# Mixer output projection: split-precision products and the residual add that consumes them, on TensorE and VectorE

A Trainium2 kernel in raw Bass, reviewed for correctness before it was run.

## The reference

~~~python
import math
import jax, jax.numpy as jnp
from jax import lax
import numpy as np
D_MODEL = 1024
BATCH = 1
SEQ = 256
DEPTH = 2
HEAD_DIM = 64
CHUNK = 64
Q_BLOCK = 128
N_HEADS_A = 8
N_HEADS_B = 8
N_HEADS_C = 8
N_HEADS_D = 8
N_KV_D = 2
LEFT_CHUNKS_C = 8
REL_CLIP = 128
WINDOW_D = 128
WINDOW_CHUNKS_D = WINDOW_D // CHUNK
D_FF = 2816
D_PLE = 256
EPS = 1e-6
NEG = -1e30
A_W = N_HEADS_A * HEAD_DIM
B_W = N_HEADS_B * HEAD_DIM
C_W = N_HEADS_C * HEAD_DIM
D_W = N_HEADS_D * HEAD_DIM
KV_W = N_KV_D * HEAD_DIM
MIX_EVEN = A_W + B_W
MIX_ODD = C_W + D_W
IN_EVEN = 3 * A_W + N_HEADS_A + 3 * B_W
IN_ODD = 3 * C_W + D_W + 2 * KV_W
kernel_name = 'hybrid_streaming_fox_sb_chunk_swa'
def rmsnorm(x, g):
    xf = x.astype(jnp.float32)
    y = xf * lax.rsqrt(jnp.mean(xf * xf, axis=-1, keepdims=True) + EPS)
    return (y * g.astype(jnp.float32)).astype(x.dtype)
def swiglu(x, w_gu, w_down):
    g, u = jnp.split(x @ w_gu, 2, axis=-1)
    return (jax.nn.silu(g) * u) @ w_down
def split_cols(t, sizes):
    return jnp.split(t, [int(c) for c in np.cumsum(sizes)[:-1]], axis=-1)
def heads(t, n):
    b, s, _ = t.shape
    return t.reshape(b, s, n, HEAD_DIM).transpose(0, 2, 1, 3)
def unheads(t):
    b, n, s, hd = t.shape
    return t.transpose(0, 2, 1, 3).reshape(b, s, n * hd)
def forgetting_attention(q, k, v, f_logit, b_f):
    b, h, s, hd = q.shape
    nb = s // Q_BLOCK
    log_f = jax.nn.log_sigmoid(f_logit.astype(jnp.float32) + b_f.astype(jnp.float32))
    F = jnp.cumsum(log_f, axis=1).transpose(0, 2, 1)
    qb = q.reshape(b, h, nb, Q_BLOCK, hd).transpose(2, 0, 1, 3, 4)
    Fq = F.reshape(b, h, nb, Q_BLOCK).transpose(2, 0, 1, 3)
    kpos = jnp.arange(s)
    scale = HEAD_DIM ** -0.5
    def block(args):
        qi, Fi, bi = args
        qpos = bi * Q_BLOCK + jnp.arange(Q_BLOCK)
        logits = (jnp.einsum('bhqd,bhkd->bhqk', qi, k).astype(jnp.float32) * scale
                  + Fi[..., None] - F[:, :, None, :])
        logits = jnp.where(kpos[None, :] <= qpos[:, None], logits, NEG)
        w = jax.nn.softmax(logits, axis=-1)
        return jnp.einsum('bhqk,bhkd->bhqd', w.astype(v.dtype), v)
    out = lax.map(block, (qb, Fq, jnp.arange(nb)))
    return out.transpose(1, 2, 0, 3, 4).reshape(b, h, s, hd)
def stick_breaking_attention(q, k, v):
    b, h, s, hd = q.shape
    nb = s // Q_BLOCK
    qb = q.reshape(b, h, nb, Q_BLOCK, hd).transpose(2, 0, 1, 3, 4)
    kpos = jnp.arange(s)
    scale = HEAD_DIM ** -0.5
    def block(args):
        qi, bi = args
        qpos = bi * Q_BLOCK + jnp.arange(Q_BLOCK)
        z = jnp.einsum('bhqd,bhkd->bhqk', qi, k).astype(jnp.float32) * scale
        strict = kpos[None, :] < qpos[:, None]
        log_1m = jnp.where(strict, jax.nn.log_sigmoid(-z), 0.0)
        incl = lax.cumsum(log_1m, axis=3, reverse=True)
        excl = jnp.concatenate([incl[..., 1:], jnp.zeros_like(incl[..., :1])], axis=-1)
        a = jnp.where(strict, jnp.exp(jax.nn.log_sigmoid(z) + excl), 0.0)
        return jnp.einsum('bhqk,bhkd->bhqd', a.astype(v.dtype), v)
    out = lax.map(block, (qb, jnp.arange(nb)))
    return out.transpose(1, 2, 0, 3, 4).reshape(b, h, s, hd)
def chunk_band(t, n_left):
    b, h, s, hd = t.shape
    nc = s // CHUNK
    tp = jnp.pad(t.reshape(b, h, nc, CHUNK, hd), ((0, 0), (0, 0), (n_left, 0), (0, 0), (0, 0)))
    band = jnp.stack([tp[:, :, o:o + nc] for o in range(n_left + 1)], axis=3)
    return band.reshape(b, h, nc, (n_left + 1) * CHUNK, hd)
def band_geometry(nc, n_left):
    band = (n_left + 1) * CHUNK
    m = jnp.arange(band)
    rel = n_left * CHUNK + jnp.arange(CHUNK)[:, None] - m[None, :]
    valid = ((jnp.arange(nc)[:, None] - n_left) * CHUNK + m[None, :]) >= 0
    return rel, valid
def chunked_relbias_attention(q, k, v, rel_table):
    b, h, s, hd = q.shape
    nc = s // CHUNK
    qc = q.reshape(b, h, nc, CHUNK, hd)
    kb = chunk_band(k, LEFT_CHUNKS_C)
    vb = chunk_band(v, LEFT_CHUNKS_C)
    rel, valid = band_geometry(nc, LEFT_CHUNKS_C)
    bias = rel_table.astype(jnp.float32)[:, jnp.clip(rel, -REL_CLIP, REL_CLIP) + REL_CLIP]
    logits = (jnp.einsum('bhcqd,bhckd->bhcqk', qc, kb).astype(jnp.float32) * HEAD_DIM ** -0.5
              + bias[:, None])
    logits = jnp.where(valid[:, None, :], logits, NEG)
    w = jax.nn.softmax(logits, axis=-1)
    return jnp.einsum('bhcqk,bhckd->bhcqd', w.astype(v.dtype), vb).reshape(b, h, s, hd)
def sliding_window_gqa(q, k, v, sink):
    b, hq, s, hd = q.shape
    hkv = k.shape[1]
    g = hq // hkv
    nc = s // CHUNK
    qc = q.reshape(b, hkv, g, nc, CHUNK, hd)
    kb = chunk_band(k, WINDOW_CHUNKS_D - 1)
    vb = chunk_band(v, WINDOW_CHUNKS_D - 1)
    rel, valid = band_geometry(nc, WINDOW_CHUNKS_D - 1)
    slopes = jnp.exp2(-8.0 * jnp.arange(1, hq + 1, dtype=jnp.float32) / hq)
    alibi = (-slopes[:, None, None] * jnp.abs(rel).astype(jnp.float32)).reshape(hkv, g, 1, CHUNK, -1)
    logits = (jnp.einsum('bkgcqd,bkcmd->bkgcqm', qc, kb).astype(jnp.float32) * HEAD_DIM ** -0.5
              + alibi)
    logits = jnp.where(valid[:, None, :], logits, NEG)
    sink_l = jnp.broadcast_to(sink.astype(jnp.float32).reshape(hkv, g, 1, 1, 1), logits.shape[:-1] + (1,))
    w = jax.nn.softmax(jnp.concatenate([logits, sink_l], axis=-1), axis=-1)[..., :-1]
    return jnp.einsum('bkgcqm,bkcmd->bkgcqd', w.astype(v.dtype), vb).reshape(b, hq, s, hd)
def even_mixer(h, w_in, b_f, w_out):
    qa, ka, va, fa, qb, kb, vb = split_cols(h @ w_in, [A_W, A_W, A_W, N_HEADS_A, B_W, B_W, B_W])
    oa = forgetting_attention(heads(qa, N_HEADS_A), heads(ka, N_HEADS_A), heads(va, N_HEADS_A), fa, b_f)
    ob = stick_breaking_attention(heads(qb, N_HEADS_B), heads(kb, N_HEADS_B), heads(vb, N_HEADS_B))
    return jnp.concatenate([unheads(oa), unheads(ob)], axis=-1) @ w_out
def odd_mixer(h, w_in, rel_table, sink, w_out):
    qc, kc, vc, qd, kd, vd = split_cols(h @ w_in, [C_W, C_W, C_W, D_W, KV_W, KV_W])
    oc = chunked_relbias_attention(heads(qc, N_HEADS_C), heads(kc, N_HEADS_C), heads(vc, N_HEADS_C), rel_table)
    od = sliding_window_gqa(heads(qd, N_HEADS_D), heads(kd, N_KV_D), heads(vd, N_KV_D), sink)
    return jnp.concatenate([unheads(oc), unheads(od)], axis=-1) @ w_out
def setup_inputs(seed: int = 0) -> dict:
    key = jax.random.key(seed)
    ks = jax.random.split(key, 24)
    f32 = jnp.float32
    ne = (DEPTH + 1) // 2
    no = DEPTH // 2
    def w(k, shape, fan_in):
        return jax.random.normal(k, shape, f32) * fan_in ** -0.5
    def gain(k, shape):
        return 1.0 + 0.01 * jax.random.normal(k, shape, f32)
    return {
        'x': jax.random.normal(ks[0], (BATCH, SEQ, D_MODEL), f32),
        'p': jax.random.normal(ks[1], (DEPTH, BATCH, SEQ, D_PLE), f32),
        'ln_ffn1': gain(ks[2], (DEPTH, D_MODEL)),
        'w_ffn1_gu': w(ks[3], (DEPTH, D_MODEL, 2 * D_FF), D_MODEL),
        'w_ffn1_down': w(ks[4], (DEPTH, D_FF, D_MODEL), D_FF),
        'ln_mix': gain(ks[5], (DEPTH, D_MODEL)),
        'w_in_even': w(ks[6], (ne, D_MODEL, IN_EVEN), D_MODEL),
        'b_forget': 1.0 + 5.0 * jax.random.uniform(ks[7], (ne, N_HEADS_A), f32),
        'w_out_even': w(ks[8], (ne, MIX_EVEN, D_MODEL), MIX_EVEN),
        'w_in_odd': w(ks[9], (no, D_MODEL, IN_ODD), D_MODEL),
        'rel_bias': 0.1 * jax.random.normal(ks[10], (no, N_HEADS_C, 2 * REL_CLIP + 1), f32),
        'sinks': 0.5 * jax.random.normal(ks[11], (no, N_HEADS_D), f32),
        'w_out_odd': w(ks[12], (no, MIX_ODD, D_MODEL), MIX_ODD),
        'ln_ffn2': gain(ks[13], (DEPTH, D_MODEL)),
        'w_ffn2_gu': w(ks[14], (DEPTH, D_MODEL, 2 * D_FF), D_MODEL),
        'w_ffn2_down': w(ks[15], (DEPTH, D_FF, D_MODEL), D_FF),
        'ln_ple': gain(ks[16], (DEPTH, D_MODEL)),
        'w_ple_gate': w(ks[17], (DEPTH, D_MODEL, D_MODEL), D_MODEL),
        'w_ple_proj': w(ks[18], (DEPTH, D_PLE, D_MODEL), D_PLE),
        'ln_final': gain(ks[19], (D_MODEL,)),
    }
def reference(x, p, ln_ffn1, w_ffn1_gu, w_ffn1_down, ln_mix, w_in_even, b_forget, w_out_even,
              w_in_odd, rel_bias, sinks, w_out_odd, ln_ffn2, w_ffn2_gu, w_ffn2_down,
              ln_ple, w_ple_gate, w_ple_proj, ln_final):
    for i in range(DEPTH):
        j = i // 2
        x = x + 0.5 * swiglu(rmsnorm(x, ln_ffn1[i]), w_ffn1_gu[i], w_ffn1_down[i])
        h = rmsnorm(x, ln_mix[i])
        if i % 2 == 0:
            x = x + even_mixer(h, w_in_even[j], b_forget[j], w_out_even[j])
        else:
            x = x + odd_mixer(h, w_in_odd[j], rel_bias[j], sinks[j], w_out_odd[j])
        x = x + 0.5 * swiglu(rmsnorm(x, ln_ffn2[i]), w_ffn2_gu[i], w_ffn2_down[i])
        gate = jax.nn.sigmoid(rmsnorm(x, ln_ple[i]) @ w_ple_gate[i])
        x = x + gate * (p[i] @ w_ple_proj[i])
    return rmsnorm(x, ln_final)
_drawn_inputs = setup_inputs
def setup_inputs(seed=0):
    import zlib
    import numpy as np
    out = dict(_drawn_inputs(seed))
    spreads = {}
    factors = {'ln_ffn1': 8.0,
     'ln_mix': 8.0,
     'rel_bias': 31.774,
     'sinks': 7.806,
     'ln_ffn2': 8.0,
     'ln_ple': 64.0,
     'ln_final': 32.215}
    for name, (base, spread) in spreads.items():
        noise = np.random.default_rng([zlib.crc32(name.encode()), seed]).standard_normal(out[name].shape)
        drawn = base * np.exp(spread * noise) if base else spread * noise
        out[name] = __import__('jax').numpy.asarray(drawn.astype(out[name].dtype))
    for name, factor in factors.items():
        out[name] = (out[name] * factor).astype(out[name].dtype)
    return out
~~~

## The kernel before

This version passed the check below.

Parts that the change does not touch are left out, as marked.

~~~python
from contextlib import ExitStack
import concourse.bass as bass
from concourse import mybir
ALU = mybir.AluOpType
ACT = mybir.ActivationFunctionType
AX_X = mybir.AxisListType.X
F32 = mybir.dt.float32
F32R = mybir.dt.float32r
BF16 = mybir.dt.bfloat16
I32 = mybir.dt.int32
P = 128
D_MODEL, SEQ, D_FF, D_PLE, DEPTH = 1024, 256, 2816, 256, 2
HD = 64
HEADS = 8
GROUP_W = HEADS * HD
CHUNK = 64
REL_CLIP = 128
KD = D_MODEL // P
KF = D_FF // P
KPLE = D_PLE // P
TOK = SEQ // P
EPS = 1e-6
BIG = 1e30
RING = 4
CH = KD * 256
CH_DOWN = (KF // 2) * P
LOGITS = 3 * P
MAGIC = 0x5F3759DF
NO_SIGN = 0x7FFFFFFF
SCALE = HD ** -0.5
# ... lines 31 to 71 left out
PLE_TILES = [("p", m) for m in range(KD)] + [("g", m) for m in range(KD)]
# ... lines 73 to 96 left out
def trunk(nc, x, p, ln_ffn1, w_ffn1_gu, w_ffn1_down, ln_mix, w_in_even, b_forget, w_out_even, w_in_odd,
# ... lines 98 to 108 left out
    rel_scratch = nc.dram_tensor("rel_scratch", [HEADS, 3 * P], F32)
    with ExitStack() as ctx:
        def sb(name, shape, dt):
            return ctx.enter_context(nc.sbuf_tensor(name, shape, dt))
        def sem(name):
            return ctx.enter_context(nc.semaphore(name))
        xT = sb("xT", [P, KD, SEQ], F32)
        xsA = sb("xsA", [P, KD, 2, SEQ], F32R)
        raw = sb("raw", [P, RING, CH], F32)
        wsp = sb("wsp", [P, RING, 2, CH], F32R)
        with ExitStack() as region:
            osp = region.enter_context(nc.sbuf_tensor("osp", [P, KD, 2, SEQ], F32R))
            qT = region.enter_context(nc.sbuf_tensor("qT", [P, 8, SEQ], F32))
            kT = region.enter_context(nc.sbuf_tensor("kT", [P, 8, SEQ], F32))
            vN = region.enter_context(nc.sbuf_tensor("vN", [P, TOK, 2 * GROUP_W], F32))
        with ExitStack() as region:
            hankel = region.enter_context(nc.sbuf_tensor("hankel", [P, HEADS, 257], F32))
        with ExitStack() as region:
            xin = region.enter_context(nc.sbuf_tensor("xin", [P, TOK, D_MODEL], F32))
            gin = region.enter_context(nc.sbuf_tensor("gin", [P, P], F32))
            proj = region.enter_context(nc.sbuf_tensor("proj", [P, KD, SEQ], F32))
            yT = region.enter_context(nc.sbuf_tensor("yT", [P, KD, SEQ], F32))
            yN = region.enter_context(nc.sbuf_tensor("yN", [P, TOK, D_MODEL], F32))
            rel_sb = region.enter_context(nc.sbuf_tensor("rel_sb", [HEADS, 3 * P], F32))
        hff = sb("hff", [P, KF, 2, SEQ], F32R)
        with ExitStack() as region:
            xsB = region.enter_context(nc.sbuf_tensor("xsB", [P, KD, 2, SEQ], F32R))
        with ExitStack() as region:
            pin = region.enter_context(nc.sbuf_tensor("pin", [P, TOK, D_PLE], F32))
            region.enter_context(nc.sbuf_tensor("pin_pad", [P, 6 * 2 * SEQ - TOK * D_PLE], F32))
            psp = region.enter_context(nc.sbuf_tensor("psp", [P, KPLE, 2, SEQ], F32R))
# ... lines 140 to 155 left out
        hidden = sb("hidden", [P, SEQ], F32)
        tile_s = sb("tile_s", [P, SEQ], F32)
        sq = sb("sq", [P, 2, SEQ], F32)
        cross = sq
# ... lines 160 to 178 left out
        ps = ctx.enter_context(nc.psum_tensor("ps", [P, 8, 512], F32))
        BANK_S, BANK_PT, BANK_F = 4, 6, 7
        BANK_O = (3, 7)
        BANK_COL, BANK_ROW = 7, 6
# ... lines 183 to 192 left out
        gu_silu, gu_prod, gu_hi, gu_lo = sem("gu_silu"), sem("gu_prod"), sem("gu_hi"), sem("gu_lo")
        resid, xs_hi, xs_lo = sem("resid"), sem("xs_hi"), sem("xs_lo")
        sq_ready, sq_added = sem("sq_ready"), sem("sq_added")
        col_done, row_done = sem("col_done"), sem("row_done")
# ... lines 197 to 199 left out
        wf_hi, wf_lo, fl_done, f_step, f_act = sem("wf_hi"), sem("wf_lo"), sem("fl_done"), sem("f_step"), sem("f_act")
        half_resid, tile_half = sem("half_resid"), sem("tile_half")
        fcum_done, fk_done, bias_ready = sem("fcum_done"), sem("fk_done"), sem("bias_ready")
        chunk_bias = sem("chunk_bias")
# ... lines 204 to 213 left out
        N_CONSTS, N_IDENT = 21, 2
        GU_START = 2
# ... lines 216 to 238 left out
        IN_TILES = [in_tiles(layer) for layer in range(DEPTH)]
        FIRST_SLOT = (12, 8)
        SLOTS = 2 * HEADS + 3
        PLE_UNITS = {"p": (0, 1, 0, 1, 0, 1, 0, 0), "g": (1, 1, 1, 1, 1, 1, 1, 0)}
# ... lines 243 to 250 left out
        def out_slots(layer, m):
            i = len(IN_TILES[layer]) - FIRST_SLOT[layer] + m
            return (i,) if i < SLOTS else ()
        def out_bank(layer, u):
            return (len(IN_TILES[layer]) - 8 + u) % 3
        def is_v(what):
# ... lines 257 to 326 left out
        def _(pool):
# ... lines 328 to 364 left out
            def squares(norm):
                for m in range(KD):
                    R = KD * norm + m
# ... lines 368 to 372 left out
                    else:
                        pool.wait_ge(sq_added, R)
                        pool.tensor_tensor(sqsum[:], sqsum[:], sq[:, R % 2], ALU.add).then_inc(sq_added, 1)
            settle()
            squares(0)
# ... lines 378 to 399 left out
        def _(act):
# ... lines 401 to 412 left out
            def advance(to):
                while ptr[0] < min(to, 2 * n_chunks):
                    split_unit(ptr[0], phase_of(ptr[0]))
                    ptr[0] += 1
            state = {"T": 0}
            def hidden_step(F, T, b, f, units):
                act.wait_ge(tile_done, T)
# ... lines 420 to 426 left out
            def gate_up(ph):
                F0, c0, T0 = ph.F0, ph.c0, state["T"]
                advance(2 * (c0 + RING))
                def straight(f):
# ... lines 431 to 446 left out
                for f in range(2 + RING * laps, KF):
                    straight(f)
                state["T"] += 2 * KF
            def next_tile():
                state["T"] += 1
                act.wait_ge(tile_done, state["T"])
            def new_stream(norm, m):
                R = KD * norm + m
                act.wait_ge(resid, R + 1)
                if norm < 8:
                    act.activation(stream(norm)[:, m, 0, :], xT[:, m], ACT.Copy, scale=gain(norm, m)).then_inc(xs_hi, 1)
                if R >= 2:
                    act.wait_ge(sq_added, R - 1)
                act.activation(sq[:, R % 2], xT[:, m], ACT.Square).then_inc(sq_ready, 1)
                if norm == 8:
                    act.activation(yT[:, m], xT[:, m], ACT.Copy, scale=gain(norm, m)).then_inc(y_ready, 1)
            nc.scalar.preload_act_table_set("silu_and_others")
            act.dma_start(wf_raw[:], w_in_even[0].rearrange("(k p) n -> p k n", p=P)[:, :, 3 * GROUP_W:3 * GROUP_W + HEADS]).then_inc(in_small, 16)
            act.dma_start(bf[:], b_forget.broadcast_to([P, HEADS])).then_inc(in_small, 16)
            act.dma_start(nsink[:], sinks.broadcast_to([P, HEADS])).then_inc(in_small, 16)
            state["T"] += KD
            act.wait_ge(gains_ready, 1)
            for m in range(KD):
# ... lines 470 to 480 left out
            def down(ph, norm):
                for m in range(KD):
                    state["T"] += 1
                    new_stream(norm, m)
                    if m < KD - 1:
                        advance(2 * (ph.c0 + 2 * m + 6))
            def mixer_in(ph, norm):
                if ph.layer == 1:
                    act.wait_ge(tile_done, state["T"])
                    src = bass.AP(rel_scratch, 0, [[1, P], [3 * P, HEADS], [1, 257]])
                    act.dma_start(hankel[:], src).then_inc(rel_back, 16)
# ... lines 492 to 517 left out
            def attention_step(layer, i):
# ... lines 519 to 551 left out
                if 3 <= i and (g - 3) % 2 == 1:
                    pair = (g - 3) // 2
                    act.wait_ge(pv_done, 2 * pair + 2)
                    act.activation(osp[:, pair % KD, 0, :], ps[:, BANK_O[pair % 2], 0:SEQ], ACT.Copy).then_inc(os_hi, 1)
            def mixer_out(ph, norm):
                for m in range(KD):
# ... lines 558 to 569 left out
            def ple(ph_proj, norm):
# ... lines 571 to 573 left out
                for kind, m in PLE_TILES:
# ... lines 575 to 577 left out
                    else:
                        act.wait_ge(g_norm, KD * layer + m + 1)
                        act.activation(silu[:], tile_s[:], ACT.Sigmoid).then_inc(g_sig, 1)
                        if m:
                            new_stream(norm, m - 1)
# ... lines 583 to 604 left out
        def _(dve):
# ... lines 606 to 614 left out
            def advance(to):
                while ptr[0] < min(to, 2 * n_chunks):
                    split_unit(ptr[0], phase_of(ptr[0]))
                    ptr[0] += 1
            state = {"T": 0, "n": 0, "o": 0, "h": 0}
            def hidden_step(F, T, b, f, units):
                dve.wait_ge(tile_done, T)
                dve.wait_ge(gu_cross, F + 1)
                dve.tensor_tensor(cross[:], ps[:, b:b + 3:2, 0:SEQ], cross[:], ALU.add).then_inc(gu_sum, 1)
                dve.wait_ge(gu_sum, F + 1 + GU_START)
                dve.tensor_tensor(gate_n[:], cross[:], rstd[:].unsqueeze(1).broadcast_to([P, 2, SEQ]),
# ... lines 626 to 634 left out
            def gate_up(ph):
                F0, T0 = ph.F0, state["T"]
                advance(2 * (ph.c0 + RING))
                def straight(f):
# ... lines 639 to 652 left out
                for f in range(2 + RING * laps, KF):
                    straight(f)
                state["T"] += 2 * KF
            def next_tile():
                state["T"] += 1
                dve.wait_ge(tile_done, state["T"])
            def low_part(norm, m):
                R = KD * norm + m
# ... lines 661 to 663 left out
                xs = stream(norm)
                dve.wait_ge(resid, R + 1)
                dve.scalar_tensor_tensor(xs[:, m, 1, :], xT[:, m], gain(norm, m), xs[:, m, 0, :].bitcast(F32),
                                         ALU.mult, ALU.subtract).then_inc(xs_lo, 1)
            def inverse_root(norm):
                def step(ins):
                    state["n"] += 1
                    ins.then_inc(nstep, 1)
                    dve.wait_ge(nstep, state["n"])
                dve.wait_ge(col_done, norm + 1)
                step(dve.tensor_scalar(var[:], ps[:, BANK_COL, 0:TOK], 1.0 / D_MODEL, EPS, ALU.mult, ALU.add))
                step(dve.tensor_scalar(rcol[:].bitcast(I32), var[:].bitcast(I32), 1, None, ALU.logical_shift_right))
                step(dve.tensor_scalar(rcol[:].bitcast(I32), rcol[:].bitcast(I32), -1.0, float(MAGIC), ALU.mult, ALU.add))
                step(dve.tensor_scalar(nhalf[:], var[:], -0.5, None, ALU.mult))
                for _ in range(2):
                    step(dve.tensor_tensor(rtmp[:], rcol[:], rcol[:], ALU.mult))
                    step(dve.tensor_tensor(rtmp[:], rtmp[:], nhalf[:], ALU.mult))
                    step(dve.scalar_tensor_tensor(rcol[:], rtmp[:], 1.5, rcol[:], ALU.add, ALU.mult))
                step(dve.tensor_tensor(rtmp[:], rcol[:], rcol[:], ALU.mult))
                step(dve.tensor_tensor(rtmp[:], rtmp[:], nhalf[:], ALU.mult))
                last = dve.scalar_tensor_tensor(rcol[:], rtmp[:], 1.5, rcol[:], ALU.add, ALU.mult)
                last.then_inc(rcol_ready, 1)
                dve.wait_ge(rcol_ready, norm + 1)
# ... lines 687 to 697 left out
            for m in range(KD):
                dve.wait_ge(tile_done, m + 1)
                dve.tensor_copy(xT[:, m], ps[:, m % 4, 0:SEQ]).then_inc(resid, 1)
                if m:
                    low_part(0, m - 1)
# ... lines 703 to 705 left out
            advance(4)
            state["T"] = KD
            dve.wait_ge(consts, N_CONSTS)
            dve.tensor_scalar(dist_swa[:].bitcast(I32), dist_swa[:].bitcast(I32), NO_SIGN, None, ALU.bitwise_and).then_inc(dist_abs, 1)
# ... lines 710 to 715 left out
            def down(ph, norm):
                for m in range(KD):
                    next_tile()
                    dve.scalar_tensor_tensor(tile_s[:], ps[:, m % 2, 0:SEQ], 0.5, xT[:, m], ALU.mult, ALU.add).then_inc(tile_half, 1)
                    state["h"] += 1
                    dve.wait_ge(tile_half, state["h"])
                    dve.scalar_tensor_tensor(xT[:, m], ps[:, m % 2, SEQ:], 0.5, tile_s[:], ALU.mult, ALU.add).then_inc(resid, 1)
                    if m < KD - 1:
                        advance(ptr[0] + 1)
# ... lines 725 to 727 left out
            def forget_gate():
                fp = ps[:, BANK_F, 0:TOK * 2 * HEADS].rearrange("p (t s h) -> p t s h", t=TOK, s=2)
                dve.wait_ge(fl_done, 1)
                for t in range(TOK):
                    last = dve.scalar_tensor_tensor(fl[:, t], fp[:, t, 0], rcol[:, t:t + 1], bf[:], ALU.mult, ALU.add)
                last.then_inc(f_biased, 1)
                dve.wait_ge(f_biased, 1)
                for t in range(TOK):
                    last = dve.scalar_tensor_tensor(fl[:, t], fp[:, t, 1], rcol[:, t:t + 1], fl[:, t], ALU.mult, ALU.add)
                last.then_inc(f_biased, 1)
                dve.wait_ge(f_biased, 2)
# ... lines 739 to 741 left out
            def mixer_in(ph, norm):
                for n, (chunk, col, what, idx, scale) in enumerate(IN_TILES[ph.layer]):
# ... lines 744 to 758 left out
                    if ph.layer == 0 and 4 <= n < 4 + HEADS:
# ... lines 760 to 762 left out
                        dve.scalar_tensor_tensor(bias[:, h, 0:P], fk[:, 0:P], fcum[:, 0, h:h + 1], mask_causal[:, 0:P],
                                                 ALU.subtract, ALU.add)
                        dve.scalar_tensor_tensor(bias[:, h, P:], fk, fcum[:, 1, h:h + 1], mask_causal[:, P:],
                                                 ALU.subtract, ALU.add).then_inc(bias_ready, 1)
                    for i in slots(ph.layer, n):
                        attention_step(ph.layer, i, in_units(ph, n - 1))
            def attention_step(layer, i, units):
# ... lines 770 to 774 left out
                if i < n:
                    _, group, h = heads[g]
                    dve.wait_ge(scores_done, g + 1)
                    S = ps[:, BANK_S + s, 0:LOGITS]
                    if g >= 2:
                        if is_sb[g - 2]:
                            dve.wait_ge(incl_done, stick_no[g - 2] + 1)
                        else:
                            dve.wait_ge(pt_done, soft_no[g - 2] + 1)
                    if not is_sb[g]:
                        if layer == 0:
                            dve.wait_ge(bias_ready, h + 1)
                        if g >= 3 * HEADS:
                            dve.wait_ge(swa_bias, h + 1)
                        B = bias_swa[:, h % 2] if g >= 3 * HEADS else bias[:, h]
                        start = nsink[:, h:h + 1] if g >= 3 * HEADS else 3e38
                        for t in range(TOK):
                            sl = slice(0, P) if t == 0 else slice(P, LOGITS)
                            dve.tensor_tensor_reduce(probs[:, s, sl], S[:, sl], B[:, sl], 1.0, start, ALU.add, ALU.min,
                                                     negmax[:, s, t:t + 1]).then_inc(logits_ready, 1)
                    else:
                        dve.tensor_scalar(probs[:, s].bitcast(I32), S.bitcast(I32), NO_SIGN, None, ALU.bitwise_and).then_inc(sb_abs, 1)
                advance(units)
                if i < n and not is_sb[g]:
                    def step(ins):
                        state["o"] += 1
                        ins.then_inc(norm_step, 1)
                        dve.wait_ge(norm_step, state["o"])
                    slot = g % 4
                    if g >= 3 * HEADS:
                        dve.wait_ge(exp_done, 2 * soft_no[3 * HEADS] + 4 * (g - 3 * HEADS + 1))
                        step(dve.tensor_tensor(rowsum[:, slot], rowsum[:, slot], sinkexp[:, slot], ALU.add))
                    else:
                        dve.wait_ge(exp_done, 2 * (soft_no[g] + 1))
                    step(dve.reciprocal(rinv[:, slot], rowsum[:, slot]))
                    for t, sl in ((0, slice(0, P)), (1, slice(P, LOGITS))):
                        last = dve.tensor_scalar(probs[:, g % 2, sl], probs[:, g % 2, sl], rinv[:, slot, t:t + 1], None, ALU.mult)
                    last.then_inc(probs_ready, 1)
                if i < n and is_sb[g]:
                    dve.wait_ge(sb_log, stick_no[g] + 1)
                    dve.scalar_tensor_tensor(probs[:, s], S, 0.0, probs[:, s], ALU.max, ALU.add).then_inc(sb_sp, 1)
                if 3 <= i and (g - 3) % 2 == 1:
                    pair = (g - 3) // 2
                    dve.wait_ge(os_hi, pair + 1)
                    dve.tensor_tensor(osp[:, pair % KD, 1, :], ps[:, BANK_O[pair % 2], 0:SEQ], osp[:, pair % KD, 0, :].bitcast(F32),
                                      ALU.subtract).then_inc(os_lo, 1)
            def mixer_out(ph, norm):
                for m in range(KD):
                    for i in out_slots(ph.layer, m):
                        attention_step(ph.layer, i, 2 * (ph.c0 + RING) - (m == 0))
                    next_tile()
                    dve.tensor_tensor(xT[:, m], ps[:, out_bank(ph.layer, m), 0:SEQ], xT[:, m], ALU.add).then_inc(half_resid, 1)
                    advance(2 * (ph.c0 + RING))
                for m in range(KD):
                    next_tile()
                    dve.wait_ge(half_resid, KD * ph.layer + m + 1)
                    dve.tensor_tensor(xT[:, m], ps[:, out_bank(ph.layer, KD + m), 0:SEQ], xT[:, m], ALU.add).then_inc(resid, 1)
                    if m:
                        low_part(norm, m - 1)
                    advance(2 * (ph.c0 + RING) + m // 2)
                low_part(norm, KD - 1)
                advance(2 * (ph.c0 + RING + 2))
                dve.wait_ge(p_hi, ph.layer + 1)
                dve.tensor_tensor(psp[:, :, 1, :], ps[:, 5, :].rearrange("p (k t) -> p k t", k=KPLE),
                                  psp[:, :, 0, :].bitcast(F32), ALU.subtract).then_inc(p_lo, 1)
            def ple(ph_proj, norm):
                layer = ph_proj.layer
                advance(2 * (ph_proj.c0 + 2))
                due = 0
                for kind, m in PLE_TILES:
                    if (kind, m) == ("p", 5):
                        inverse_root(norm - 1)
                    next_tile()
                    if kind == "g":
                        dve.tensor_tensor(tile_s[:], ps[:, ple_bank(kind, m), 0:SEQ], rstd[:], ALU.mult).then_inc(g_norm, 1)
                    if (kind, m) != ("g", KD - 1):
                        advance(ptr[0] + due)
                        due = PLE_UNITS[kind][m]
                    if kind == "g":
                        dve.wait_ge(proj_ready, KD * layer + m + 1)
                        dve.wait_ge(g_sig, KD * layer + m + 1)
                        dve.tensor_tensor(silu[:], silu[:], proj[:, m], ALU.mult).then_inc(g_prod, 1)
                        dve.wait_ge(g_prod, KD * layer + m + 1)
                        dve.tensor_tensor(xT[:, m], xT[:, m], silu[:], ALU.add).then_inc(resid, 1)
                        if m:
                            low_part(norm, m - 1)
                low_part(norm, KD - 1)
                advance(ptr[0] + due)
            norm = 1
            for n, ph in enumerate(phases):
                if ph.kind == "gu":
                    inverse_root(norm - 1)
                    gate_up(ph)
                elif ph.kind == "down":
                    down(ph, norm)
                    norm += 1
                elif ph.kind == "in":
                    mixer_in(ph, norm - 1)
                elif ph.kind == "out":
                    mixer_out(ph, norm)
                    norm += 1
                elif ph.kind == "proj":
# ... lines 877 to 883 left out
        def _(pe):
            reader = {}
            def reuse(bank):
                if bank in reader:
                    pe.wait_ge(*reader[bank])
            def product(bank, weights, moving, first, last, ready=None):
                whi, wlo = weights
                if ready is not None:
                    pe.wait_ge(*ready)
                out_ = ps[:, bank, 0:SEQ]
                pe.matmul(out_, whi, moving[:, 0, :], start=first, stop=False)
                pe.matmul(out_, whi, moving[:, 1, :], start=False, stop=False)
                return pe.matmul(out_, wlo, moving[:, 0, :], start=False, stop=last)
            def wide_product(bank, weights, moving, first, last, ready=None):
                whi, wlo = weights
                if ready is not None:
                    pe.wait_ge(*ready)
                pe.matmul(ps[:, bank, :], whi, moving.rearrange("p s t -> p (s t)"), start=first, stop=False)
                return pe.matmul(ps[:, bank, SEQ:], wlo, moving[:, 0, :], start=False, stop=last)
            def chunk_w(slot, k, col, width=256):
                base = k * width + col
                return wsp[:, slot, 0, base:base + P], wsp[:, slot, 1, base:base + P]
            def tile8(bank, slot, col, xs, xs_base=None, sem_=None, form=product):
                for k in range(KD):
                    ready = (sem_, xs_base + k + 1) if xs_base is not None else None
                    mm = form(bank, chunk_w(slot, k, col), xs[:, k], k == 0, k == KD - 1, ready)
                mm.then_inc(tile_done, 1)
                return mm
            def column_sums(norm):
                pe.wait_ge(sq_added, KD * (norm + 1))
                if norm in (2, 6):
                    pe.wait_ge(os_lo, KD * (1 + norm // 6))
                for t in range(TOK):
                    mm = pe.matmul(ps[:, BANK_COL, t:t + 1], sqsum[:, t * P:(t + 1) * P], cumtri[:, 2 * P - 1:2 * P],
                                   start=True, stop=True)
                mm.then_inc(col_done, 1)
            def spread_rows(norm):
                if norm == 2 or norm == 6:
                    pe.wait_ge(pt_ready, soft_no[-1] + 1 if norm == 6 else HEADS)
                for t in range(TOK):
                    pe.wait_ge(rdiag_ready, 2 * norm + t + 1)
                    mm = pe.matmul(ps[:, BANK_ROW, t * P:(t + 1) * P], negones[:], rdiag[:, t], start=True, stop=True)
                mm.then_inc(row_done, 1)
            def chunk_ready(c, lap=0):
                pe.wait_ge(lo, 2 * c + 2 + 2 * RING * lap)
            def gate_up(ph, norm):
                c0, F0 = ph.c0, ph.F0
                xs = stream(norm)
                for r in range(2):
                    chunk_ready(c0 + r)
                    for n in range(2):
                        bank = 2 * r + n
                        reuse(bank)
                        tile8(bank, (c0 + r) % RING, n * P, xs, KD * norm if (r, n) == (0, 0) else None, xs_lo,
                              form=wide_product)
                        if (r, n) == (0, 0):
                            column_sums(norm)
# ... lines 941 to 945 left out
                with pe.Fori(0, (ph.chunks - 2) // RING) as i:
                    for r in range(RING):
                        c, pair = c0 + 2 + r, 1 + r // 2
                        chunk_ready(c, lap=i)
                        for n in range(2):
                            if r % 2 == 0:
                                pe.wait_ge(gu_sum, F0 + 2 * (pair - 2) + n + 1 + GU_START + RING * i)
                            tile8(gu_bank(2 * pair) + 2 * (r % 2) + n, c % RING, n * P, xs, form=wide_product)
                for b in range(4):
                    reader[b] = (gu_sum, F0 + KF - 1 + b % 2 + GU_START)
            def down(ph, norm):
                half = KF // 2
                R0 = KD * (norm + 1)
                def row_tile(m, lap=0):
                    bank = m % 2
                    for part in range(2):
                        c = ph.c0 + 2 * m + part
                        chunk_ready(c, lap)
                        for k in range(half):
                            f = part * half + k
                            ready = (gu_lo, ph.F0 + f + 1) if m == 0 else None
                            mm = wide_product(bank, chunk_w(c % RING, k, 0, P), hff[:, f], f == 0, f == KF - 1, ready)
                    mm.then_inc(tile_done, 1)
                for m in range(2):
                    reuse(m)
                    row_tile(m)
                with pe.Fori(0, KD // 2 - 1) as i:
                    for m in (2, 3):
                        pe.wait_ge(resid, R0 + m - 1 + 2 * i)
                        row_tile(m, lap=i)
                for b in range(2):
                    reader[b] = (resid, R0 + KD - 1 + b)
            def token_tile(out_, t, xs, weights):
                for k in range(KD):
# ... lines 980 to 982 left out
                    pe.matmul(out_, xhi, w[:, 1], start=False, stop=False)
                    mm = pe.matmul(out_, xlo, w[:, 0], start=False, stop=k == KD - 1)
                return mm
            def forget_logits(xs):
                pe.wait_ge(wf_lo, 1)
                for t in range(TOK):
                    out_ = ps[:, BANK_F, 2 * HEADS * t:2 * HEADS * (t + 1)]
                    for k in range(KD):
                        mm = pe.matmul(out_, xs[:, k, 0, t * P:(t + 1) * P], wf[:, :, k, :], start=k == 0, stop=True,
                                       skip_group_check=k > 0)
                        mm = pe.matmul(out_[:, 0:HEADS], xs[:, k, 1, t * P:(t + 1) * P], wf[:, 0, k, :], start=False,
                                       stop=True, skip_group_check=True)
                mm.then_inc(fl_done, 1)
            def forget_sums():
                tri, ones = cumtri[:, 0:P], cumtri[:, P:]
# ... lines 998 to 1033 left out
            def scores(g):
                layer, group, h = heads[g]
                s, (rows, qt), kt = g % 2, head_q(g), head_k(g)
                S = ps[:, BANK_S + s]
# ... lines 1038 to 1047 left out
            def scores_pair(g):
# ... lines 1049 to 1058 left out
                for t, sl, keys in ((0, slice(0, P), P), (1, slice(P, LOGITS), SEQ)):
                    for e in (g, g + 1):
                        rows, qt = head_q(e)
                        mm = pe.matmul(ps[:, BANK_S + e % 2, sl], qT[rows, qt, t * P:(t + 1) * P], kT[rows, head_k(e), 0:keys],
                                       start=True, stop=True)
                        if t == 1:
                            mm.then_inc(scores_done, 1)
            def middle(g):
                s = g % 2
                if not is_sb[g]:
# ... lines 1069 to 1071 left out
                    for b in range(3):
                        mm = pe.transpose(ps[:, BANK_PT, b * P:(b + 1) * P], probs[:, s, b * P:(b + 1) * P], ident[:])
                    mm.then_inc(pt_done, 1)
                else:
                    S, sp_ = ps[:, BANK_S + s], probs[:, s]
# ... lines 1077 to 1089 left out
                else:
                    pe.wait_ge(pt_ready, soft_no[g] + 2)
                pair = g // 2
                if pair % KD < 2:
                    reuse(BANK_O[pair % 2])
                else:
                    pe.wait_ge(os_lo, pair - 1)
                for e in (g, g + 1):
                    rows = slice(HD * (e % 2), HD * (e % 2 + 1))
                    pe.matmul(ps[rows, BANK_O[pair % 2], 0:SEQ], vN[:, 0, head_v(e):head_v(e) + HD], probsT[:, e % 2, 0:SEQ],
                              start=True, stop=False)
                for e in (g, g + 1):
                    rows = slice(HD * (e % 2), HD * (e % 2 + 1))
                    pe.matmul(ps[rows, BANK_O[pair % 2], P:SEQ], vN[:, 1, head_v(e):head_v(e) + HD], probsT[:, e % 2, SEQ:LOGITS],
                              start=False, stop=True).then_inc(pv_done, 1)
            def attention_step(layer, i, norm, tile=None):
                first, n = 2 * HEADS * layer, 2 * HEADS
                g = first + i
                if i == 0:
                    pe.wait_ge(rstd_ready, norm + 1)
                    if layer == 0:
                        pe.wait_ge(bias_ready, HEADS)
                        pe.wait_ge(f_step, 4)
                    else:
                        pe.wait_ge(p_lo, 1)
                if i < n and is_sb[g]:
                    scores(g)
                elif i < n and i % 2 == 0:
                    scores_pair(g)
                if tile is not None:
                    tile()
                if 1 <= i <= n:
                    middle(g - 1)
                if i >= 3 and i % 2 == 1:
                    values_pair(g - 3)
                if i == n + 2:
                    for b in range(2):
                        reader[BANK_O[b]] = (os_lo, (first + n) // 2 - 1 + b)
            def out_half(ph, m, half, norm):
                bank, c = out_bank(ph.layer, KD * half + m), ph.c0 + m // 2
                chunk_ready(c)
                reuse(bank)
                for k in range(KD // 2):
                    f = KD // 2 * half + k
                    ready = (os_lo, KD * ph.layer + f + 1) if m == 0 else None
                    mm = product(bank, chunk_w(c % RING, f, (m % 2) * P), osp[:, f], k == 0, k == KD // 2 - 1, ready)
                mm.then_inc(tile_done, 1)
                reader[bank] = (half_resid, KD * ph.layer + m + 1) if half == 0 else (resid, KD * (norm + 1) + m + 1)
            def mixer_out(ph, norm):
                for m in range(KD):
                    if out_slots(ph.layer, m):
                        attention_step(ph.layer, out_slots(ph.layer, m)[0], norm, lambda: out_half(ph, m, 0, norm))
                    else:
                        out_half(ph, m, 0, norm)
                for m in range(KD):
                    out_half(ph, m, 1, norm)
                    if m == 5:
                        pe.wait_ge(in_p, 16 * (ph.layer + 1))
                        for k in range(KPLE):
                            for t in range(TOK):
                                mm = pe.transpose(ps[:, 5, k * SEQ + t * P:k * SEQ + (t + 1) * P], pin[:, t, k * P:(k + 1) * P], ident[:])
                        mm.then_inc(p_t, 1)
            def ple(ph_proj, ph_gate, norm):
                for kind, m in PLE_TILES:
                    bank = ple_bank(kind, m)
                    c = ph_proj.c0 if kind == "p" else ph_gate.c0 + m // 2
                    chunk_ready(c)
                    reuse(bank)
                    if kind == "p":
                        if m == 0:
                            pe.wait_ge(p_lo, ph_proj.layer + 1)
                        for k in range(KPLE):
                            mm = product(bank, chunk_w(c % RING, k, m * P, D_MODEL), psp[:, k], k == 0, k == KPLE - 1)
                        mm.then_inc(tile_done, 1)
                    else:
                        tile8(bank, c % RING, (m % 2) * P, stream(norm), KD * norm if m == 0 else None, xs_lo)
                    reader[bank] = (proj_ready if kind == "p" else g_norm, KD * ph_proj.layer + m + 1)
                    if (kind, m) == ("p", 4):
                        column_sums(norm)
                    if (kind, m) == ("g", 0):
                        spread_rows(norm)
            pe.wait_ge(consts, N_IDENT)
            pe.wait_ge(in_g, 16 * 5)
            G = (4 * DEPTH + 1) * KD
            pe.transpose(ps[:, 6, 0:G], gin[0:G, :], ident[0:G, 0:G]).then_inc(gains_t, 1)
            pe.wait_ge(in_x, 16 * TOK)
            for m in range(KD):
                if m >= 4:
                    pe.wait_ge(resid, m - 3)
                for t in range(TOK):
                    mm = pe.transpose(ps[:, m % 4, t * P:(t + 1) * P], xin[:, t, m * P:(m + 1) * P], ident[:])
                mm.then_inc(tile_done, 1)
                reader[m % 4] = (resid, m + 1)
            pe.wait_ge(consts, N_CONSTS)
            norm = 0
# ... lines 1185 to 1198 left out
            def result(half):
                for t in range(TOK):
                    bank = (4, 0)[half] + t
                    reuse(bank)
                    for j in range(4):
                        m = 4 * half + j
                        pe.wait_ge(y_ready, m + 1)
                        mm = pe.transpose(ps[:, bank, j * P:(j + 1) * P], yT[:, m, t * P:(t + 1) * P], ident[:])
                    mm.then_inc(y_turned, 1)
            result(0)
            column_sums(8)
            result(1)
_INS = ['x', 'p', 'ln_ffn1', 'w_ffn1_gu', 'w_ffn1_down', 'ln_mix', 'w_in_even', 'b_forget', 'w_out_even', 'w_in_odd',
        'rel_bias', 'sinks', 'w_out_odd', 'ln_ffn2', 'w_ffn2_gu', 'w_ffn2_down', 'ln_ple', 'w_ple_gate', 'w_ple_proj',
        'ln_final']
def kernel(**inputs):
# ... lines 1215 to 1220 left out
    for name in _INS:
        a = _np.ascontiguousarray(inputs[name])
        arrays[f"in_{name}_dram"] = a
        args.append(nc.dram_tensor(f"in_{name}_dram", a.shape, _mybir.dt.from_np(a.dtype), kind="ExternalInput").ap())
    args.append(nc.dram_tensor("out_0_dram", (1, SEQ, D_MODEL), _mybir.dt.float32, kind="ExternalOutput").ap())
# ... lines 1226 to 1229 left out
~~~

## The change

The mixer's output projection is moved from three 256-column matmuls per k step to the wide form that the feed-forward phases already use. One 512-column matmul applies the high weights to both activation parts, and one 256-column matmul applies the low weights. The main sum then sits in the lower half of the PSUM bank and the correction sum in the upper half. VectorE therefore folds both halves into the residual through `tile_s`, in the same two-step way as `down`. The aim is fewer TensorE instructions at the same accuracy.

~~~diff
--- before.py
+++ after.py
@@ -817,19 +817,24 @@
                     pair = (g - 3) // 2
                     dve.wait_ge(os_hi, pair + 1)
                     dve.tensor_tensor(osp[:, pair % KD, 1, :], ps[:, BANK_O[pair % 2], 0:SEQ], osp[:, pair % KD, 0, :].bitcast(F32),
                                       ALU.subtract).then_inc(os_lo, 1)
+            def add_tile(m, bank):
+                dve.tensor_tensor(tile_s[:], ps[:, bank, 0:SEQ], xT[:, m], ALU.add).then_inc(tile_half, 1)
+                state["h"] += 1
+                dve.wait_ge(tile_half, state["h"])
+                return dve.tensor_tensor(xT[:, m], ps[:, bank, SEQ:], tile_s[:], ALU.add)
             def mixer_out(ph, norm):
                 for m in range(KD):
                     for i in out_slots(ph.layer, m):
                         attention_step(ph.layer, i, 2 * (ph.c0 + RING) - (m == 0))
                     next_tile()
-                    dve.tensor_tensor(xT[:, m], ps[:, out_bank(ph.layer, m), 0:SEQ], xT[:, m], ALU.add).then_inc(half_resid, 1)
+                    add_tile(m, out_bank(ph.layer, m)).then_inc(half_resid, 1)
                     advance(2 * (ph.c0 + RING))
                 for m in range(KD):
                     next_tile()
                     dve.wait_ge(half_resid, KD * ph.layer + m + 1)
-                    dve.tensor_tensor(xT[:, m], ps[:, out_bank(ph.layer, KD + m), 0:SEQ], xT[:, m], ALU.add).then_inc(resid, 1)
+                    add_tile(m, out_bank(ph.layer, KD + m)).then_inc(resid, 1)
                     if m:
                         low_part(norm, m - 1)
                     advance(2 * (ph.c0 + RING) + m // 2)
                 low_part(norm, KD - 1)
@@ -1131,9 +1136,9 @@
                 reuse(bank)
                 for k in range(KD // 2):
                     f = KD // 2 * half + k
                     ready = (os_lo, KD * ph.layer + f + 1) if m == 0 else None
-                    mm = product(bank, chunk_w(c % RING, f, (m % 2) * P), osp[:, f], k == 0, k == KD // 2 - 1, ready)
+                    mm = wide_product(bank, chunk_w(c % RING, f, (m % 2) * P), osp[:, f], k == 0, k == KD // 2 - 1, ready)
                 mm.then_inc(tile_done, 1)
                 reader[bank] = (half_resid, KD * ph.layer + m + 1) if half == 0 else (resid, KD * (norm + 1) + m + 1)
             def mixer_out(ph, norm):
                 for m in range(KD):
~~~

## The check

The check is the build for the chip, then a run in the instruction-level simulator with its race detector on. The run must end, and the outputs must be finite and agree with the reference within bounds. The ways it can end:

A. it passes
B. a data race: two accesses to the same memory (SBUF, PSUM or DRAM) that nothing orders, a PSUM bank conflict among them
C. a semaphore race: a wait that different increments can meet, or an increment or clear that is not ordered with a wait and can change what the wait sees
D. deadlock or hang: instructions wait on each other for ever, whether the build finds the cycle, the simulator stops, or the run times out
E. NaN or inf turns up in an output or on the way
F. wrong values: finite, but they differ from the reference by more than the check allows
G. a read of memory that was never written or still holds another tile's data, or an access out of bounds
H. the build refuses the kernel: no space, an operand or instruction that the hardware rules do not allow, or a check of the builder such as low-precision accumulation
I. the chip stops the program with an error

## The review, before the run

**PSUM columns.** `wide_product` now fills all 512 fp32 columns of `out_bank`, which is always bank 0, 1 or 2. That is exactly one 2 KiB bank, so the size is legal.
- Concurrent attention uses banks 4 and 5 (scores), 6 (transposes) and 3 and 7 (values). The `p` transposes use bank 5. None of these touches banks 0–2.
- Earlier users of the upper halves are the gate/up and down tiles, which end long before and are covered by `reader`.
- Any forget-gate use is closed by `pe.wait_ge(bias_ready, HEADS)` at attention slot 0.

**Accumulation flags.** `start=first` on the full-width matmul clears the bank once at k = 0. The low-weight matmul then adds into `SEQ:` with `start=False`. The PSUM page of the Trainium skill says a first matmul clears the written bits of the whole bank, so one group across both halves is the safe form. `gate_up` and `down` already pass with the same function.

**Shapes.** `osp[:, f]` is `[P, 2, SEQ]` F32R and contiguous, the same shape as `hff[:, f]`. The flattening rearrange holds.

**Bank reuse.** PE waits on `half_resid` or `resid` through `reader[bank]`. Both are incremented by the second add, which is issued only after `dve.wait_ge(tile_half, state["h"])`. The release therefore covers both reads of the bank. `tile_done` is still incremented once per tile by the last matmul, and PE finishes matmuls in order.

**Semaphore counts.**
- `tile_half` is raised only by VectorE and waited on there through the shared `state["h"]`.
- `down` contributes 4 × 8 = 32 and `mixer_out` 2 × 16 = 32, for 64 in all. Each wait immediately follows its own increment, so no stale count can satisfy it.
- `half_resid` stays at 8 per layer and `resid` at 8 per norm, so ACT, Pool and PE waits keep their values.

**Deadlock.** The only new wait is on VectorE's own preceding instruction, which has its operands. `advance` targets, attention slots and tile order are unchanged.

**`xT` hazards.** The first add reads `xT[:, m]`. The second writes it after the `tile_half` wait. In the second half, `dve.wait_ge(half_resid, KD * ph.layer + m + 1)` still precedes the read. ACT reads only after `resid`.

**`tile_s` against other engines.** In the visible code its only foreign reader is ACT's Sigmoid in `ple`, and VectorE waits on `g_sig` before moving on. If attention or setup code in the omitted lines also uses it as scratch, there would be a conflict. Nothing visible suggests that.

**`tile_s` against itself: the place of least trust.**
- The second add of tile m reads `tile_s`; the first add of tile m+1 overwrites it.
- In the second half, `low_part(norm, m - 1)` waits for the previous tile's `resid`, not for tile m's. `next_tile()` waits for a matmul that does not depend on tile m.
- In the first half, a tile without an attention slot has no wait on `half_resid` at all.
- So this write-after-read rests on VectorE program order.
- The VectorE page of the Trainium skill warns about same-engine read-after-write, and that pair is guarded here by `tile_half`. For write-after-read, the earlier instruction streams its inputs ahead of the later one's outputs.
- The passing version already relies on in-order VectorE completion. In `ple`, ACT overwrites `silu` after `g_norm` of m+1, with no wait on the preceding add that read it.
- That is supporting evidence but not the identical pair. A detector demanding a semaphore here would report a race.

**Operand rules.** Each new add takes one PSUM and one SBUF input and writes fp32 SBUF, so it respects the limit of one PSUM tensor input per VectorE instruction.

**Numerics.** The lower half holds Σ whi·xhi. The upper half holds Σ (whi·xlo + wlo·xhi). Adding both to `xT` gives the same three terms with a different rounding order. All 512 columns that are read have been written.

Chances: A 0.73, B 0.15, C 0.01, D 0.03, E 0.01, F 0.04, G 0.01, H 0.02, I 0.00.

Forecast: A

## The result

The version failed with a data race.

~~~text
RaceCondition: Single-core race (core 0)
WRITE(tile_s) without proper synchronization with prior op READ(tile_s) which is DVE instruction #399, but this WRITE is only synchronized with DVE instructions through #398.
Prior Instruction I-3469 : DVE TensorTensor wait:S[tile_half]>=12 out=[dt.float32@xT_set+768:[[2048, 128], [1, 256]]] in=[dt.float32@ps_set+768:[[4096, 128], [1, 256]], dt.float32@tile_s_set:[[256, 128], [1, 256]]] op=AluOpType.add  update:S[half_resid]++1
Current Instruction I-3473 : DVE TensorTensor wait:S[tile_done]>=89 out=[dt.float32@tile_s_set:[[256, 128], [1, 256]]] in=[dt.float32@ps_set+1024:[[4096, 128], [1, 256]], dt.float32@xT_set+1024:[[2048, 128], [1, 256]]] op=AluOpType.add  update:S[tile_half]++1
~~~

## The repair

A later version passed the same check. Against the failing version:

~~~diff
--- before.py
+++ after.py
@@ -812,34 +812,36 @@
                     last.then_inc(probs_ready, 1)
                 if i < n and is_sb[g]:
                     dve.wait_ge(sb_log, stick_no[g] + 1)
                     dve.scalar_tensor_tensor(probs[:, s], S, 0.0, probs[:, s], ALU.max, ALU.add).then_inc(sb_sp, 1)
                 if 3 <= i and (g - 3) % 2 == 1:
                     pair = (g - 3) // 2
                     dve.wait_ge(os_hi, pair + 1)
                     dve.tensor_tensor(osp[:, pair % KD, 1, :], ps[:, BANK_O[pair % 2], 0:SEQ], osp[:, pair % KD, 0, :].bitcast(F32),
                                       ALU.subtract).then_inc(os_lo, 1)
-            def add_tile(m, bank):
+            def add_tile(m, bank, done):
+                if m:
+                    dve.wait_ge(*done)
                 dve.tensor_tensor(tile_s[:], ps[:, bank, 0:SEQ], xT[:, m], ALU.add).then_inc(tile_half, 1)
                 state["h"] += 1
                 dve.wait_ge(tile_half, state["h"])
                 return dve.tensor_tensor(xT[:, m], ps[:, bank, SEQ:], tile_s[:], ALU.add)
             def mixer_out(ph, norm):
                 for m in range(KD):
                     for i in out_slots(ph.layer, m):
                         attention_step(ph.layer, i, 2 * (ph.c0 + RING) - (m == 0))
                     next_tile()
-                    add_tile(m, out_bank(ph.layer, m)).then_inc(half_resid, 1)
+                    add_tile(m, out_bank(ph.layer, m), (half_resid, KD * ph.layer + m)).then_inc(half_resid, 1)
                     advance(2 * (ph.c0 + RING))
+                dve.wait_ge(half_resid, KD * (ph.layer + 1))
                 for m in range(KD):
                     next_tile()
-                    dve.wait_ge(half_resid, KD * ph.layer + m + 1)
-                    add_tile(m, out_bank(ph.layer, KD + m)).then_inc(resid, 1)
+                    add_tile(m, out_bank(ph.layer, KD + m), (resid, KD * norm + m)).then_inc(resid, 1)
                     if m:
                         low_part(norm, m - 1)
                     advance(2 * (ph.c0 + RING) + m // 2)
                 low_part(norm, KD - 1)
                 advance(2 * (ph.c0 + RING + 2))
                 dve.wait_ge(p_hi, ph.layer + 1)
                 dve.tensor_tensor(psp[:, :, 1, :], ps[:, 5, :].rearrange("p (k t) -> p k t", k=KPLE),
                                   psp[:, :, 0, :].bitcast(F32), ALU.subtract).then_inc(p_lo, 1)
             def ple(ph_proj, norm):
~~~

## Why

**The fault.** The new `add_tile` uses one scratch tile, `tile_s`, on every trip. Its first add writes `tile_s` and its second add reads it. The line `dve.wait_ge(tile_half, state["h"])` orders the write before the read inside one trip. No line of `add_tile` makes the next trip's write wait for that read.

**Which trip.** In the tool message, `xT_set+768` is 3 × 256, so the prior instruction is the second add of m = 3. It reads `ps_set+768`, the upper half of bank 1. `xT_set+1024` makes the current instruction the first add of m = 4, reading the lower half of bank 2.

The counts agree:
- `tile_half` stands at 8 after one `down`, and m = 0 to 3 bring it to 12.
- `tile_done` is 8 for setup, 44 for `gate_up` and 8 for `down`, which is 60. Five output tiles bring 89 if there are 24 input tiles.
- The `in_tiles` lines are left out, but 24 also gives `out_bank` 1 and 2 for m = 3 and 4.

This is layer 0, first half.

**What VectorE had observed.** `tile_half >= 12` proves that the first add of m = 3 completed, which fits "through #398". The second add, #399, raises `half_resid`. VectorE waits on nothing that follows from that increment before m = 4:
- `out_slots(0, 4)` is slot 24 − 12 + 4 = 16, so `i == n`. The `i < n` branches with their `norm_step` or `sb_log` waits are skipped. What remains in the visible lines is `dve.wait_ge(os_hi, pair + 1)`, which ACT raises after `pv_done`.
- `tile_done >= 89` comes from PE. PE's `reuse(bank)` for bank 2 holds the entry left by m = 1, which is `half_resid >= 2`. With three banks in rotation, PE can run ahead of the m = 3 add.

For m = 1 to 3 the slots are 13 to 15, all below 16. Those branches hold VectorE waits that plausibly ordered the earlier reads in passing, which would explain why the first report is at m = 4. The ACT side of `sb_log` and the order of heads are left out, so this is inference.

**The repair.**
- `if m: dve.wait_ge(*done)` in `add_tile` is the line that removes the reported race. At m = 4 it waits for `half_resid >= 4`, which is exactly the increment of the reported reader.
- In the second half `done` is `(resid, KD * norm + m)`. For layer 0 the VectorE `norm` is 2 and `resid` stands at 16 on entry. The wait is 16 + m, met by the second add of m − 1. By the visible lines it is needed, because `low_part(norm, m - 1)`, the wait on that tile, comes only after tile m's adds.
- `dve.wait_ge(half_resid, KD * (ph.layer + 1))` covers the crossing from m = 7 of the first half to m = 0 of the second, where `done` is skipped. It also replaces the per-tile wait that ordered `xT`, and is stronger.

These waits are a cure and not a mask: each makes the writer wait until the reader has completed. The matmul change to `wide_product` is untouched by the repair and takes no part in the reported conflict; it is only the reason why the add has two steps.

**Not settled.** The message names only the first conflict. Whether the second half or layer 1 would also have been reported was not run. How `down`, with the same scratch pattern, is ordered from trip to trip cannot be read from the visible lines. A `low_part` call there would supply a `resid` wait, but lines 725 to 727 are left out.

## On a chip

Nothing shown says that it would do harm. The VectorE page of the Trainium skill measures stale data for a same-engine read-after-write with no semaphore, but gives no measurement for a write that follows a read in a strict FIFO engine. Here another VectorE subtract is also issued in between, so it may be that only the checker objects; not run on a chip.

## The review in hindsight

The review found the exact pair and named it as the place of least trust: "The second add of tile m reads `tile_s`; the first add of tile m+1 overwrites it." It also wrote that a detector demanding a semaphore would report a race. It then gave B 0.15 and forecast A.

The step that went wrong is the weight put on a sentence that is itself true: "The passing version already relies on in-order VectorE completion." The precedent in `ple` is a different case. There ACT waits on `g_norm`, raised by a VectorE instruction later than the add that read `silu`. That is an observed semaphore, and in-order completion extends it backwards to the add. At m = 4 of `mixer_out` nothing observed covers the second add of m = 3. The precedent shows that a later increment counts for earlier instructions. It does not show that bare program order counts.

The second slip was to limit the first-half doubt to "a tile without an attention slot". A slot with `i >= n` has no `norm_step` or `sb_log` wait either. Tracing m = 4 would have shown this: slot 16 equals `n`, the visible lines before the write wait only on `os_hi` and `tile_done`, and PE's `reuse` is satisfied by `half_resid >= 2`. The code's habit of self-waits in `inverse_root`, `norm_step` and `g_prod` also hinted at a check that does not credit program order alone, though those waits guard read-after-write pairs.

## What to carry to other kernels

When a change introduces a scratch tile that each loop trip writes and then reads, check two orderings: write to read inside the trip, and read to the next trip's write, even when both are on one engine. For the second, name the wait that observes, directly or through another engine, the reader's own increment or, on an in-order engine such as VectorE here, that of a later compute instruction, or an explicit drain between the two; the race detector in this run did not accept program order. Trace the drain trips, where the branches whose waits ordered things by accident are skipped, and count how many trips a rotated bank lets the producer run ahead.
